# A change to a kernel

A Trainium2 kernel in raw Bass. Each change is traced through the code before it is run; then its result is given, and at the end why.

## The inputs

From the reference program:

~~~python
D_MODEL = 1024
BATCH = 1
SEQ = 256
DEPTH = 2
MIX_WIDTH = D_MODEL // 4
HEAD_DIM = 64
N_BRANCH = 4
A_WIDTH = MIX_WIDTH
A_GROUPS = A_WIDTH // HEAD_DIM
A_GROUP_DIM = A_WIDTH // A_GROUPS
A_CHUNK = 128
B_HEADS = MIX_WIDTH // HEAD_DIM
B_HEAD_DIM = HEAD_DIM
B_ROT_DIM = B_HEAD_DIM // 4
MOBA_BLOCK = 256
MOBA_TOPK = 3
MOBA_QBLK = 32
C_WIDTH = MIX_WIDTH
CONV_WIDTH = 3
D_HEADS = MIX_WIDTH // HEAD_DIM
D_NOPE = 64
D_ROPE = 32
D_V = 64
D_Q_LORA = 192
D_KV_LORA = 128
MLA_QBLK = 128
D_FF = 4 * D_MODEL
ROPE_THETA = 500000.0
NORM_EPS = 1e-6
SPLIT_SIZES = (A_WIDTH, A_WIDTH,
               B_HEADS * B_HEAD_DIM, B_HEADS * B_HEAD_DIM, B_HEADS * B_HEAD_DIM,
               C_WIDTH, C_WIDTH, C_WIDTH,
               D_Q_LORA, D_KV_LORA, D_ROPE,
               N_BRANCH * D_MODEL)
IN_COLS = (2 * A_WIDTH + 3 * B_HEADS * B_HEAD_DIM + 3 * C_WIDTH
           + D_Q_LORA + D_KV_LORA + D_ROPE + N_BRANCH * D_MODEL)
F32 = jnp.float32
def setup_inputs(seed: int = 0) -> dict:
    key = jax.random.key(seed)
    ks = jax.random.split(key, 20)
    L = DEPTH
    def nrm(k, shape, fan_in):
        return jax.random.normal(k, shape, F32) * (fan_in ** -0.5)
    def gain(k, shape):
        return 1.0 + 0.05 * jax.random.normal(k, shape, F32)
    return {
        'x': jax.random.normal(ks[0], (BATCH, SEQ, D_MODEL), F32),
        'g_pre_mix': gain(ks[1], (L, D_MODEL)),
        'w_in': nrm(ks[2], (L, D_MODEL, IN_COLS), D_MODEL),
        'a_ln_g': gain(ks[3], (L, A_WIDTH)),
        'a_ln_b': 0.02 * jax.random.normal(ks[4], (L, A_WIDTH), F32),
        'a_w_s': nrm(ks[5], (L, A_GROUPS, A_CHUNK, A_CHUNK), A_CHUNK),
        'a_b_s': gain(ks[6], (L, A_GROUPS, A_CHUNK)),
        'c_w_conv': nrm(ks[7], (L, CONV_WIDTH, C_WIDTH), CONV_WIDTH),
        'd_q_norm_g': gain(ks[8], (L, D_Q_LORA)),
        'd_w_uq': nrm(ks[9], (L, D_Q_LORA, D_HEADS, D_NOPE + D_ROPE), D_Q_LORA),
        'd_kv_norm_g': gain(ks[10], (L, D_KV_LORA)),
        'd_w_ukv': nrm(ks[11], (L, D_KV_LORA, D_HEADS, D_NOPE + D_V), D_KV_LORA),
        'w_branch': nrm(ks[12], (L, N_BRANCH, MIX_WIDTH, D_MODEL), MIX_WIDTH),
        'w_out': nrm(ks[13], (L, D_MODEL, D_MODEL), D_MODEL),
        'g_post_mix': gain(ks[14], (L, D_MODEL)),
        'g_pre_mlp': gain(ks[15], (L, D_MODEL)),
        'w_mlp_in': nrm(ks[16], (L, D_MODEL, D_FF), D_MODEL),
        'w_mlp_out': nrm(ks[17], (L, D_FF, D_MODEL), D_FF),
        'g_post_mlp': gain(ks[18], (L, D_MODEL)),
    }
def setup_inputs(seed=0):
    import zlib
    import numpy as np
    out = dict(_drawn_inputs(seed))
    spreads = {}
    factors = {'a_ln_g': 3.367, 'a_ln_b': 8.0, 'd_q_norm_g': 8.0, 'd_kv_norm_g': 4.335, 'a_b_s': 2.882}
    for name, (base, spread) in spreads.items():
        noise = np.random.default_rng([zlib.crc32(name.encode()), seed]).standard_normal(out[name].shape)
        drawn = base * np.exp(spread * noise) if base else spread * noise
        out[name] = __import__('jax').numpy.asarray(drawn.astype(out[name].dtype))
    for name, factor in factors.items():
        out[name] = (out[name] * factor).astype(out[name].dtype)
    return out
~~~

## The kernel

This version passes the check below. Parts that the changes do not touch are left out, as marked.

~~~python
from contextlib import ExitStack
import concourse.bass as bass
from concourse import mybir
F32 = mybir.dt.float32
F32R = mybir.dt.float32r
ALU = mybir.AluOpType
ACT = mybir.ActivationFunctionType
P = 128
NORM_EPS = 1e-6
LN_EPS = 1e-5
GELU_CUBE = 0.044715
GELU_SCALE = 0.7978845608028654
# ... lines 13 to 16 left out
def hybrid_trunk(nc: bass.Bass, x_in: bass.AP, g_pre_mix: bass.AP, w_in: bass.AP, a_ln_g: bass.AP,
# ... lines 18 to 22 left out
    L, D, _ = w_in.shape
    S = x_in.shape[1]
    T = S // P
    KT = D // P
    MIX = w_branch.shape[2]
    FT = MIX // P
    NB = w_branch.shape[1]
    HEADS, HD = MIX // 64, 64
    FF = w_mlp_in.shape[2]
    A_GROUPS = a_w_s.shape[1]
    D_IN = Q_LORA + KV_LORA + D_ROPE
    QK = D_NOPE + D_ROPE
    assert (T, KT, FT, NB, HEADS, A_GROUPS) == (2, 8, 2, 4, 4, 4)
    COL_AV, COL_C, COL_D = MIX, 5 * MIX, 8 * MIX
    COL_GATE = COL_D + D_IN
    CHUNK = 2048
    FFC = CHUNK // KT
    STEPS = FF // FFC
    C_D, C_FEAT, C_GATE, C_BRANCH, C_OUT, C_MLP = 4, 8, 12, 28, 32, 36
    CHUNKS = C_MLP + 2 * STEPS
    C_IN2, C_LOOP = C_MLP + 2, C_MLP + 4
# ... lines 44 to 50 stand in the diff
            return ctx.enter_context(nc.sbuf_tensor(name, shape, dt))[:]
        def sem(name):
            return ctx.enter_context(nc.semaphore(name))
        psum = ctx.enter_context(nc.psum_tensor("banks", [P, 8, 512], F32))[:]
        raw = sb("raw", [P, RAW, CHUNK // 2])
        w_hi = sb("w_hi", [P, RING, CHUNK], F32R)
        w_lo = sb("w_lo", [P, RING, CHUNK], F32R)
        x = sb("x", [P, T, D])
        xT_both = sb("xT_both", [P, KT, 2, S], F32R)
        xT_hi = xT_both[:, :, 0, :]
        xT_lo = xT_both[:, :, 1, :]
        brT_hi = sb("brT_hi", [P, NB * FT, S], F32R)
        brT_lo = sb("brT_lo", [P, NB * FT, S], F32R)
# ... lines 64 to 76 left out
        gate_th = sb("gate_th", [P, NB * 2 * KT * P])
        gate_v = gate_th.rearrange("p (i j n) -> p i j n", i=NB, j=4)
        th1 = gate_th[:, 2048:4096]
        th2 = gate_th[:, 4096:6144]
        th3 = gate_th[:, 6144:8192]
# ... lines 82 to 86 left out
        ln_g = th2[:, 1024:1280]
        ln_b = th2[:, 1280:1536]
        u2 = th2[:, 1536:2048]
        z = th3[:, 0:FT * (S + 2)].rearrange("p (f n) -> p f n", f=FT)
# ... lines 91 to 96 stand in the diff
        qTB = sb("qTB", [P, FT, S])
        kTB = sb("kTB", [P, FT, S])
        qTD = sb("qTD", [P, HEADS, S])
        kTD = sb("kTD", [P, HEADS, S])
# ... lines 101 to 105 left out
        vec_rows = sb("vec_rows", [9, P])
# ... lines 107 to 124 left out
        row_sum = sb("row_sum", [P, 2, T, HEADS])
        inv_sum = sb("inv_sum", [P, 2, T, HEADS])
        start_mark = sb("start_mark", [P, 3])
# ... lines 128 to 133 stand in the diff
        chunk_used = sem("chunk_used")
        x_landed = [sem(f"x_landed{i}") for i in range(2 * T)]
        tables_landed = sem("tables_landed")
# ... lines 137 to 143 left out
        side_landed = sem("side_landed")
        consts_ready = sem("consts_ready")
# ... lines 146 to 217 left out
        merged_ready = sem("merged_ready")
# ... lines 219 to 245 left out
        assert len(UNITS) == 16
# ... lines 247 to 251 left out
        PAIRS = STEPS // 2 - 2
# ... lines 253 to 258 left out
        def shape_of(c):
# ... lines 260 to 263 left out
            if c < C_BRANCH:
                return KT, 256
            if c < C_MLP:
                return 2, D
            return (KT, FFC) if c < C_IN2 or (c % 2 == 0 and c < CHUNKS - 3) else (2, D)
        def size_of(c):
            k, n = shape_of(c)
            return k * n
        def halves(c):
# ... lines 273 to 278 stand in the diff
        def both(c):
            return view(w_hi, c), view(w_lo, c)
        def nth(l, per_layer, i):
            return l * per_layer + i + 1
        def used(l, c):
            return nth(l, CHUNKS, c) + RING
        def split_done(l, c, i=0):
            return nth(l, HALVES, part_of(c, halves(c) - 1) + 8 * i) + 2 * RING
        def row_half(k, t, h):
            return 4 * k + 2 * t + h
        def hidden_slot(k):
            return 4 if k == STEPS - 1 else 2 * (k % 2)
        def columns(h):
            return slice(h * (D // 2), (h + 1) * (D // 2))
# ... lines 293 to 295 left out
        @block.sync
        def _(sp):
            def load(l, c, src, i=0):
                k, n = shape_of(c)
# ... lines 300 to 310 stand in the diff
                if l > 0:
                    sp.dma_start(gain_pre, g_pre_mix[l].partition_broadcast(P)).then_inc(gain_pre_landed, 16)
                for c in range(C_D):
# ... lines 314 to 320 stand in the diff
                    (vec_rows[0:6, :], c_w_conv[l].rearrange("k (f p) -> (k f) p", p=P)),
                    (vec_rows[6:7, :], d_q_norm_g[l, 0:P].unsqueeze(0)),
                    (vec_rows[7:8, 0:Q_LORA - P], d_q_norm_g[l, P:Q_LORA].unsqueeze(0)),
                    (vec_rows[8:9, :], d_kv_norm_g[l].unsqueeze(0)),
# ... lines 325 to 328 left out
                    (w_uq[0:Q_LORA - P, 1, :], d_w_uq[l, P:Q_LORA].rearrange("r h e -> r (h e)")),
                    (w_ukv, d_w_ukv[l].rearrange("r h e -> r (h e)")),
                ]
# ... lines 332 to 337 stand in the diff
                    k0 = 2 * (c - C_D)
                    load(l, c, w_in_v[l, :, k0:k0 + 2, COL_D:COL_D + D_IN])
                for c in range(C_FEAT, C_GATE):
                    col = COL_C + 256 * (c - C_FEAT) if c < C_GATE - 1 else 0
                    load(l, c, w_in_v[l, :, :, col:col + 256])
                sp.wait_ge(xn_ready, nth(l, 8, row_half(0, 1, 1)))
                sp.dma_start(gain_pre, g_pre_mlp[l].partition_broadcast(P)).then_inc(gain_pre_landed, 16)
                sp.dma_start(gain_post, g_post_mix[l].partition_broadcast(P)).then_inc(gain_post_landed, 16)
# ... lines 346 to 355 left out
                load(l, C_IN2, mlp_in_v[l, 2])
                load(l, C_LOOP - 1, mlp_out_v[l, 0])
                with sp.Fori(0, PAIRS) as i:
# ... lines 359 to 362 left out
                load(l, CHUNKS - 4, mlp_in_v[l, STEPS - 1])
                for k in range(STEPS - 3, STEPS):
                    load(l, CHUNKS - STEPS + k, mlp_out_v[l, k])
                sp.wait_ge(y_scaled, nth(l, 8, row_half(0, 1, 1)))
                sp.dma_start(gain_post, g_post_mlp[l].partition_broadcast(P)).then_inc(gain_post_landed, 16)
            for t in range(T):
                for h in range(2):
                    sp.wait_ge(x_updated, 8 + nth(L - 1, 8, row_half(1, t, h)))
                    sp.dma_start(out_v[t, :, columns(h)], x[:, t, columns(h)]).then_inc(stored, 16)
            sp.wait_ge(stored, 2 * 16 * T)
        @block.scalar
# ... lines 374 to 384 stand in the diff
            def x_squares(l, k, t):
                for h in range(2):
                    if k == 0:
# ... lines 388 to 393 left out
            def y_square(l, k, t, h):
                if t == T - 1 and h == 1:
                    act.wait_ge(chunk_used, used(l, (C_MLP if k == 0 else CHUNKS) - 1))
# ... lines 397 to 401 left out
            def xT_evacuate(l, k, t, blocks=range(2)):
                for b in blocks:
                    act.wait_ge(xT_psum, nth(l, 8, row_half(k, t, b)))
                    nc.scalar.copy(xT_hi[:, 4 * b:4 * b + 4, t * P:(t + 1) * P],
                                   psum[:, 4 + 2 * t + b, :].rearrange("p (k n) -> p k n", k=4)
                                   ).then_inc(xT_hi_ready, 1)
            def gate_tanh(l, g, t):
                if t == 0:
                    act.wait_ge(gate_psum, nth(l, 8, g))
                else:
                    act.wait_ge(chunk_used, used(l, C_GATE + 2 * g + 1))
                nc.scalar.activation(gate_v[:, g // 2, 2 * t + g % 2, :], psum[:, 6 + t, :], ACT.Tanh,
                                     scale=0.5).then_inc(gate_ready, 1)
            def merged_hi(l, t):
                for b in range(2):
                    act.wait_ge(mergedT_psum, nth(l, 4, 2 * t + b))
                    nc.scalar.activation(xT_hi[:, 4 * b:4 * b + 4, t * P:(t + 1) * P],
# ... lines 419 to 426 left out
            def head_copy(l, h):
                act.wait_ge(probsT_psum, nth(l, 8, h))
                nc.scalar.copy(probsT[:, h % 2, :], psum[:, 2, 0:3 * P]).then_inc(probsT_copied, 1)
            def branch_hi(l, i, src):
                nc.scalar.copy(brT_hi[:, FT * i:FT * i + FT, :].rearrange("p f n -> p (f n)"), src
                               ).then_inc(brT_hi_ready, 1)
            def side_step(l, s):
                if C_GATE < s <= C_BRANCH and (s - C_GATE) % 2 == 0:
                    gate_tanh(l, (s - C_GATE) // 2 - 1, 0)
                if s == 4:
                    act.wait_ge(vec_psum, nth(l, 1, 0))
                    nc.scalar.copy(vec_cols, psum[:, 6, 0:9]).then_inc(vec_copied, 1)
                    act.wait_ge(wsT_psum, nth(l, 1, 0))
                    nc.scalar.copy(w_sT.rearrange("p g t -> p (g t)"), psum[:, 7, :]).then_inc(wsT_copied, 1)
                    act.wait_ge(proj_copied, nth(l, 4, 3))
                    nc.scalar.activation(av_tmp, proj[:, :, 0:MIX], ACT.Square).then_inc(av_squared, 1)
                if s == 6:
                    act.wait_ge(av_inner, nth(l, 1, 0))
                    nc.scalar.activation(av_tmp, av_tmp, ACT.Tanh, scale=GELU_SCALE).then_inc(av_tanh, 1)
                    for n, dst in enumerate((qTB, kTB)):
                        act.wait_ge(qkTB_psum, nth(l, 2, n))
                        nc.scalar.copy(dst.rearrange("p f n -> p (f n)"), psum[:, 6 + n, :]).then_inc(qkTB_copied, 1)
                if s == 8:
                    act.wait_ge(chunk_used, used(l, C_FEAT - 1))
                    for t in range(T):
                        nc.scalar.copy(d_in[:, t, :], psum[:, 4 + t, 0:D_IN]).then_inc(d_in_copied, 1)
# ... lines 453 to 457 left out
                if s == 10:
                    act.wait_ge(d_latentT_psum, nth(l, 1, 0))
                    act.wait_ge(vec_copied, nth(l, 1, 0))
                    nc.scalar.activation(cqT[:, 0, :], psum[:, 4, 0:S], ACT.Copy, scale=vec_cols[:, 6:7])
                    nc.scalar.activation(ckvT, psum[:, 4, S:2 * S], ACT.Copy, scale=vec_cols[:, 8:9])
# ... lines 463 to 475 left out
                if s == 12:
                    act.wait_ge(chunk_used, used(l, C_GATE - 1))
# ... lines 478 to 481 left out
                if s in (13, 14):
                    for n in range(2):
                        j = 2 * (s - 13) + n
                        act.wait_ge(qkTD_psum, nth(l, 4, j))
                        dst = (qTD, kTD)[j // 2][0:QK, 2 * (j % 2):2 * (j % 2) + 2, :]
# ... lines 487 to 504 left out
            def proj_copy(l, g, t):
                if t == 0:
                    act.wait_ge(proj0_psum, nth(l, 2, g))
                else:
                    act.wait_ge(chunk_used, used(l, 2 * g + 1))
                nc.scalar.copy(proj[:, t, 512 * g:512 * g + 512], psum[:, 2 * t + g, :]).then_inc(proj_copied, 1)
            nc.scalar.dma_start(gain_rows, g_pre_mix[0].rearrange("(k p) -> k p", p=P)).then_inc(gain_rows_landed, 16)
            x_squares(0, 0, 0)
            for l in range(L):
# ... lines 514 to 567 left out
                split_half(l, C_IN2, 0)
                x_squares(l, 1, 1)
                split_half(l, C_IN2, 1)
                def hidden_copy(t):
                    if t == 0:
                        act.wait_ge(hidden0_psum, nth(l, 1, 0))
                    else:
                        act.wait_ge(chunk_used, used(l, C_MLP + 1))
                    nc.scalar.copy(hidden_rows[:, t, 0:2 * FFC], psum[:, 2 * t, :]).then_inc(hidden_copied, 1)
                hidden_copy(0)
                xT_evacuate(l, 1, 1)
                split(l, C_IN2 + 1)
                split(l, C_LOOP)
                hidden_copy(1)
                def hidden_hi(k):
# ... lines 583 to 585 left out
                    act.wait_ge(relu_ready, nth(l, STEPS, k))
                    nc.scalar.activation(brT_hi[:, 2 * k:2 * k + 2, :].rearrange("p f n -> p (f n)"),
                                         hidden_relu[:, k, :], ACT.Square).then_inc(hidden_hi_ready, 1)
                def hidden_copy_part(k, i=0):
                    act.wait_ge(chunk_used, used(l, C_MLP + 2 * k - (2 if k == STEPS - 1 else 1) + 4 * i))
                    act.wait_ge(relu_ready, nth(l, STEPS, k - 1 + 2 * i))
                    bank = 4 + 2 * (k % 2)
                    nc.scalar.copy(hidden_part.rearrange("p (f n) -> p f n", f=2), psum[:, bank:bank + 2, S:2 * S]
                                   ).then_inc(part_copied, 1)
                def hidden_round(k, i=0):
                    act.wait_ge(hidden_squared, nth(l, STEPS, k + 2 * i))
                    nc.scalar.copy(brT_hi[:, hidden_slot(k):hidden_slot(k) + 2, :].rearrange("p f n -> p (f n)"),
# ... lines 598 to 609 left out
                split(l, CHUNKS - 2)
                hidden_copy_part(STEPS - 2)
                hidden_round(STEPS - 2)
                split(l, CHUNKS - 1)
                hidden_copy_part(STEPS - 1)
                hidden_round(STEPS - 1)
# ... lines 616 to 627 left out
        def _(dve):
            v = nc.vector
            def split_half(l, c, h, i=0):
                q = part_of(c, h)
# ... lines 632 to 638 stand in the diff
                    split_half(l, c, h, i)
            def normalise(l, k, t):
                if (l, k) != (0, 0):
                    dve.wait_ge(gain_pre_landed, 16 * (2 * l + k))
# ... lines 643 to 647 left out
            def xT_evacuate(l, k, t, blocks=range(2)):
                for b in blocks:
                    dve.wait_ge(xT_hi_ready, nth(l, 8, row_half(k, t, b)))
                    cut = slice(t * P, (t + 1) * P)
                    v.tensor_tensor(xT_lo[:, 4 * b:4 * b + 4, cut],
                                    psum[:, 4 + 2 * t + b, :].rearrange("p (k n) -> p k n", k=4),
                                    xT_hi[:, 4 * b:4 * b + 4, cut].bitcast(F32), ALU.subtract
                                    ).then_inc(xT_lo_ready, 1)
            def normalise_first():
                dve.wait_ge(gain_cols_psum, 1)
                v.tensor_copy(gain_cols, psum[:, 2, 0:KT]).then_inc(gain_cols_ready, 1)
# ... lines 659 to 696 left out
            def head_mask(l, h):
                scale = -(float(HD) ** -0.5 if h < 4 else float(QK) ** -0.5)
                dve.wait_ge(scores_psum, nth(l, 8, h))
                bank = psum[:, h % 2, :]
                apart(dve)
                v.tensor_tensor_reduce(probs[:, h % 2, 0:P], bank[:, 0:P], causal[:, P:2 * P], scale, 3.0e38,
                                       ALU.add, ALU.min, neg_max[:, h % 2, 0:1]).then_inc(scores_masked, 1)
                v.tensor_tensor_reduce(probs[:, h % 2, P:3 * P], bank[:, P:3 * P], causal, scale, 3.0e38,
# ... lines 705 to 714 left out
            def branch_lo(l, i, order, src):
# ... lines 716 to 720 left out
            def side_step(l, s):
# ... lines 722 to 750 left out
                if s == 7:
# ... lines 752 to 757 left out
                    wide = [P, T, MIX]
                    v.tensor_tensor(av2, av2, ln_g.unsqueeze(1).broadcast_to(wide), ALU.mult).then_inc(ln_scaled, 1)
                    dve.wait_ge(ln_scaled, nth(l, 1, 0))
                    v.tensor_tensor(av2, av2, ln_b.unsqueeze(1).broadcast_to(wide), ALU.add).then_inc(ln_ready, 1)
# ... lines 762 to 769 left out
                if s == 11:
                    dve.wait_ge(chunk_used, used(l, C_FEAT + 2))
# ... lines 772 to 775 left out
                    v.tensor_tensor(z[:, :, 2:S + 2], conv, banks[2], ALU.mult).then_inc(z_ready, 1)
# ... lines 777 to 833 left out
            def gate_unit(l, n):
                i, t, h = UNITS[n]
                if n in FREES_CHUNK:
                    dve.wait_ge(chunk_used, used(l, C_BRANCH + i))
# ... lines 838 to 844 left out
            def add_last(l, t, h):
# ... lines 846 to 848 left out
                v.tensor_tensor(merged[:, j, :], merged[:, j, :], gate_v[:, 3, j, :], ALU.add
                                ).then_inc(merged_ready, 1)
            def merged_lo(l, t):
                for b in range(2):
                    dve.wait_ge(mergedT_hi_ready, nth(l, 4, 2 * t + b))
                    cut = slice(t * P, (t + 1) * P)
# ... lines 855 to 858 left out
            v.memset(start_mark[:, 0:1], 0.0).then_inc(lo_ready, 2 * RING)
            v.memset(start_mark[:, 1:2], 0.0).then_inc(chunk_used, RING)
            v.memset(start_mark[:, 2:3], 0.0).then_inc(x_updated, 8)
            for l in range(L):
# ... lines 863 to 936 left out
                def hidden_square(k, i=0):
                    if k >= 1:
                        dve.wait_ge(hidden_lo_ready, nth(l, STEPS, k - 1 + 2 * i))
                    if k >= 2:
                        dve.wait_ge(part_copied, nth(l, STEPS - 2, k - 2 + 2 * i))
                        bank = 4 + 2 * (k % 2)
# ... lines 943 to 945 left out
                    dve.wait_ge(relu_ready, nth(l, STEPS, k + 2 * i))
                    v.scalar_tensor_tensor(hidden_sq, hidden_relu[:, k % 2, :], 0.0, hidden_relu[:, k % 2, :],
                                           ALU.max, ALU.mult).then_inc(hidden_squared, 1)
                def hidden_low(k, i=0):
                    dve.wait_ge(hidden_squared, nth(l, STEPS, k + 2 * i))
                    dve.wait_ge(hidden_hi_ready, nth(l, STEPS, k + 2 * i))
# ... lines 952 to 991 left out
        def _(pool):
            g = nc.gpsimd
            sp_tables = rope_tables.rearrange("(t p) n -> p t n", p=P)
            g.memset(ident, 0.0).then_inc(consts_ready, 1)
            pool.wait_ge(consts_ready, 1)
            g.affine_select(out=ident, in_=ident, compare_op=ALU.not_equal, fill=1.0, base=0,
                            pattern=[[-1, P]], channel_multiplier=1).then_inc(consts_ready, 1)
            g.memset(causal, 0.0).then_inc(consts_ready, 1)
            g.memset(minus_half, -0.5).then_inc(consts_ready, 1)
            g.memset(vec_rows, 0.0).then_inc(consts_ready, 1)
            g.memset(norm_eps, NORM_EPS).then_inc(consts_ready, 1)
            g.memset(ln_eps, 4 * LN_EPS).then_inc(consts_ready, 1)
            pool.wait_ge(consts_ready, 7)
            g.affine_select(out=causal[:, P:2 * P], in_=causal[:, P:2 * P], compare_op=ALU.is_ge, fill=MASKED,
                            base=0, pattern=[[-1, P]], channel_multiplier=1).then_inc(consts_ready, 1)
# ... lines 1007 to 1045 left out
        def _(pe):
            def product(dst, lhs, rhs, first, last):
                (l_hi, l_lo), (r_hi, r_lo) = lhs, rhs
                nc.tensor.matmul(dst, l_hi, r_hi, start=first, stop=False)
                nc.tensor.matmul(dst, l_hi, r_lo, start=False, stop=False)
                return nc.tensor.matmul(dst, l_lo, r_hi, start=False, stop=last)
            def wait_chunk(l, c, i=0):
                pe.wait_ge(lo_ready, split_done(l, c, i))
            def transpose_x(l, k, t):
                for b in range(2):
                    pe.wait_ge(xn_ready, nth(l, 8, row_half(k, t, b)))
                    for j in range(4):
                        kt = 4 * b + j
                        last = nc.tensor.transpose(psum[:, 4 + 2 * t + b, j * P:(j + 1) * P],
                                                   xn[:, t, kt * P:(kt + 1) * P], ident)
                    last.then_inc(xT_psum, 1)
            def transpose_merged(l, t):
                for b in range(2):
                    pe.wait_ge(merged_ready, nth(l, 4, 2 * t + b))
# ... lines 1065 to 1068 left out
            def xT(kt, cut=slice(0, S)):
                return xT_hi[:, kt, cut], xT_lo[:, kt, cut]
            def tokens(t):
                return slice(t * P, (t + 1) * P)
            def feature_major(l, c, bank, f=None):
                hi, lo = both(c)
                for f in range(2) if f is None else (f,):
                    cut = slice(f * P, (f + 1) * P)
                    for kt in range(KT):
                        last = product(psum[:, bank, f * S:(f + 1) * S], (hi[:, kt, cut], lo[:, kt, cut]), xT(kt),
                                       kt == 0, kt == KT - 1)
                return last
            def feature_major_wide(l, c, bank, f):
                hi, lo = both(c)
                cut = slice(f * P, (f + 1) * P)
                for kt in range(KT):
                    wide = (psum[:, bank, :], hi[:, kt, cut], xT_both[:, kt, :, :].rearrange("p b n -> p (b n)"))
                    narrow = (psum[:, bank, 0:S], lo[:, kt, cut], xT_hi[:, kt, :])
                    if kt < KT - 1:
                        nc.tensor.matmul(*wide, start=kt == 0, stop=False)
                        nc.tensor.matmul(*narrow, start=False, stop=False)
                    else:
# ... lines 1091 to 1096 stand in the diff
            def hidden_transposes(l, t):
                pe.wait_ge(hidden_copied, nth(l, 2, t))
                for k in range(2):
                    for f in range(2):
                        last = nc.tensor.transpose(psum[:, 1 + 2 * k, f * S + t * P:f * S + (t + 1) * P],
# ... lines 1102 to 1104 left out
            def pair_scores(l, p):
# ... lines 1106 to 1113 left out
                for h in (2 * p, 2 * p + 1):
                    n = h % 4
                    part = slice(64 * (n % 2), 64 * (n % 2) + 64)
# ... lines 1117 to 1120 left out
                for h, (q, k) in enumerate(heads):
                    nc.tensor.matmul(psum[:, h, P:3 * P], q[:, P:S], k, start=True, stop=True
# ... lines 1123 to 1131 left out
            def pair_values(l, p):
# ... lines 1133 to 1138 left out
                bank = psum[:, (3, 5)[p // 2], f * S:(f + 1) * S]
                for t in range(T):
                    for h in range(2):
# ... lines 1142 to 1144 left out
                        last = nc.tensor.matmul(bank[64 * h:64 * h + 64, t * P:S], v, probsT[:, h, 2 * t * P:(2 + t) * P],
                                                start=t == 0, stop=t == 1)
                last.then_inc(attn_psum, 1)
            def side_after(l, c):
# ... lines 1149 to 1156 left out
                if c == 5:
                    pe.wait_ge(ropeB_ready, nth(l, 1, 0))
                    pe.wait_ge(wsT_copied, nth(l, 1, 0))
                    for n in range(2):
                        for f in range(FT):
                            for t in range(T):
                                o = MIX * (1 + n) + f * P
                                last = nc.tensor.transpose(psum[:, 6 + n, f * S + t * P:f * S + (t + 1) * P],
                                                           proj[:, t, o:o + P], ident)
                        last.then_inc(qkTB_psum, 1)
                if c == 9:
                    pe.wait_ge(d_normed, nth(l, 1, 0))
                    pe.wait_ge(ssD_ready, nth(l, 4, 3))
                    for t in range(T):
                        nc.tensor.transpose(psum[:, 4, t * P:(t + 1) * P], d_in[:, t, 0:P], ident)
                        nc.tensor.transpose(psum[:, 4, S + t * P:S + (t + 1) * P],
# ... lines 1173 to 1176 left out
                if c == 10:
# ... lines 1178 to 1181 left out
                    for t in range(T):
                        dst = psum[:, 4 + t, 0:HEADS * QK]
                        nc.tensor.matmul(dst, cqT[:, 0, tokens(t)], w_uq[:, 0, :], start=True, stop=False)
                        nc.tensor.matmul(dst, cqT[:, 1, tokens(t)], w_uq[:, 1, :], start=False, stop=True
                                         ).then_inc(qD_psum, 1)
                    for t in range(T):
                        nc.tensor.matmul(psum[:, 6 + t, :], ckvT[:, tokens(t)], w_ukv, start=True, stop=True
                                         ).then_inc(kvD_psum, 1)
                if c in (12, 13):
# ... lines 1191 to 1195 left out
                    src = (qD, kD)[n]
                    for b in range(2):
                        for j in range(2):
                            for t in range(T):
                                last = nc.tensor.transpose(psum[0:QK, 4 + b, j * S + t * P:j * S + (t + 1) * P],
                                                           src[:, t, 2 * b + j, :], ident)
                        last.then_inc(qkTD_psum, 1)
                if c == 14:
                    pe.wait_ge(ln_ready, nth(l, 1, 0))
                    pe.wait_ge(qkTD_copied, nth(l, 4, 3))
                    for g in range(A_GROUPS):
                        part = slice(64 * (g % 2), 64 * (g % 2) + 64)
                        for t in range(T):
                            o = (g // 2) * S + t * P
# ... lines 1210 to 1215 left out
                    head_transpose(l, c - 14)
                if c in (13, 15, 17, 19):
                    pair_scores(l, (c - 13) // 2)
# ... lines 1219 to 1225 stand in the diff
                        kt = 4 * h + j
                        last = nc.tensor.transpose(psum[:, 6 + h, j * P:(j + 1) * P],
                                                   gain_cols[:, kt:kt + 1].broadcast_to([P, P]), ident)
                    last.then_inc(gain_psum, 1)
# ... lines 1230 to 1238 stand in the diff
                    hi, lo = both(0)
                    dst = psum[:, 0, :]
                    pe.wait_ge(xT_hi_ready, 1)
                    pe.wait_ge(hi_ready, 1)
                    for kt in range(2):
                        nc.tensor.matmul(dst, xT_hi[:, kt, tokens(0)], hi[:, kt, :], start=kt == 0, stop=False)
                    pe.wait_ge(lo_ready, split_done(0, 0) - 1)
                    for kt in range(2):
                        nc.tensor.matmul(dst, xT_hi[:, kt, tokens(0)], lo[:, kt, :], start=False, stop=False)
                    pe.wait_ge(xT_lo_ready, 1)
                    for kt in range(2):
                        nc.tensor.matmul(dst, xT_lo[:, kt, tokens(0)], hi[:, kt, :], start=False, stop=False)
                for g, t in PROJ_ORDER:
                    for kh in range(2):
                        c = 2 * g + kh
                        if (l, c, t) == (0, 0, 0):
                            first_products()
# ... lines 1256 to 1262 stand in the diff
                            kt = 4 * kh + j
                            last = product(psum[:, 2 * t + g, :], xT(kt, tokens(t)), (hi[:, j, :], lo[:, j, :]),
                                           kt == 0, kt == KT - 1)
                        if t == 1:
                            last.then_inc(chunk_used, 1)
                        elif kh == 1:
                            last.then_inc(proj0_psum, 1)
                side_after(l, 3)
                for c in range(C_D, C_FEAT):
                    wait_chunk(l, c)
                    hi, lo = both(c)
                    for t in range(T):
                        for j in range(2):
                            kt = 2 * (c - C_D) + j
                            last = product(psum[:, 4 + t, 0:D_IN], xT(kt, tokens(t)), (hi[:, j, :], lo[:, j, :]),
                                           kt == 0, kt == KT - 1)
                    last.then_inc(chunk_used, 1)
                    side_after(l, c)
                pe.wait_ge(proj_copied, nth(l, 4, 3))
                for c in range(C_FEAT, C_GATE):
                    wait_chunk(l, c)
                    feature_major(l, c, c - C_FEAT).then_inc(chunk_used, 1)
                    side_after(l, c)
                pe.wait_ge(qkvD_copied, nth(l, 1, 0))
                for c in range(C_GATE, C_BRANCH):
                    g, kh = (c - C_GATE) // 2, (c - C_GATE) % 2
                    wait_chunk(l, c)
                    hi, lo = both(c)
                    for t in range(T):
                        if kh == 0 and g >= 1:
                            pe.wait_ge(gate_ready, nth(l, 16, 2 * (g - 1) + t))
                        for j in range(4):
                            kt = 4 * kh + j
                            last = product(psum[:, 6 + t, :], xT(kt, tokens(t)), (hi[:, j, :], lo[:, j, :]),
                                           kt == 0, kt == KT - 1)
                        if kh == 1 and t == 0:
                            last.then_inc(gate_psum, 1)
                    last.then_inc(chunk_used, 1)
                    side_after(l, c)
                for n, (i, t, h) in enumerate(UNITS):
# ... lines 1303 to 1309 left out
                    elif n >= 2:
                        pe.wait_ge(gate_ready, nth(l, 16, 12 + n))
                    hi, lo = both(c)
                    for kt in range(FT):
                        b = FT * i + kt
# ... lines 1315 to 1321 stand in the diff
                    for j in range(2):
                        kt = 2 * (c - C_OUT) + j
                        last = product(psum[:, 2 * t + h, :], xT(kt, tokens(t)),
                                       (hi[:, j, columns(h)], lo[:, j, columns(h)]), kt == 0, kt == KT - 1)
# ... lines 1326 to 1336 left out
                for c in range(C_OUT, C_MLP):
# ... lines 1338 to 1341 left out
                    for h in range(2):
                        last = output(l, c, 1, h)
                        if c == C_MLP - 1 and h == 0:
                            last.then_inc(y_psum, 1)
# ... lines 1346 to 1352 stand in the diff
                        hi, lo = both(C_MLP + k)
                        for kt in range(KT):
                            if k == 0 and kt % 4 == 0:
                                pe.wait_ge(xT_lo_ready, nth(l, 8, row_half(1, t, kt // 4)))
                            last = product(psum[:, 2 * t, k * FFC:(k + 1) * FFC], xT(kt, tokens(t)),
                                           (hi[:, kt, :], lo[:, kt, :]), kt == 0, kt == KT - 1)
                        if t == 1:
# ... lines 1360 to 1368 stand in the diff
                    wait_chunk(l, c, i)
                    pe.wait_ge(hidden_lo_ready, nth(l, STEPS, k + 2 * i))
                    if first:
                        pe.wait_ge(relu_ready, nth(l, STEPS, 1))
                    hi, lo = both(c)
                    for t in tiles:
                        for h in cols:
                            for j in range(2):
                                n = hidden_slot(k) + j
                                mm = product(psum[:, 2 * t + h, :],
                                             (brT_hi[:, n, tokens(t)], brT_lo[:, n, tokens(t)]),
                                             (hi[:, j, columns(h)], lo[:, j, columns(h)]),
                                             first and j == 0, last and j == 1)
                            if t == 1 and h == 1:
# ... lines 1383 to 1391 stand in the diff
                        pe.wait_ge(relu_ready, nth(l, STEPS, 1 + b + 2 * i))
                        mlp_in(3 + b, C_LOOP + 2 * b, i).then_inc(chunk_used, 1)
                        mlp_out(1 + b, C_LOOP + 2 * b + 1, i)
                pe.wait_ge(relu_ready, nth(l, STEPS, STEPS - 3))
                mlp_in(STEPS - 1, CHUNKS - 4).then_inc(chunk_used, 1)
                for t in range(T):
                    for k in range(STEPS - TAIL, STEPS - 1):
                        mlp_out(k, CHUNKS - STEPS + k, tiles=(t,))
                    mlp_out(STEPS - 1, CHUNKS - 1, last=True, tiles=(t,), cols=(0,))
                    if t == T - 1 and l + 1 < L:
                        transpose_x(l + 1, 0, 0)
                    mlp_out(STEPS - 1, CHUNKS - 1, last=True, tiles=(t,), cols=(1,))
# ... lines 1404 to 1432 left out
~~~

## The check

Each version is built for the chip and then run in the instruction-level simulator with its race detector on. The run must end, and the outputs must be finite and agree with the reference within bounds. A version can fail by a data race, a semaphore race, a deadlock, NaN or inf, wrong values, a read of memory that it has not written, or a refusal by the build. The simulator fills memory that was never written with NaN and refuses most reads of bytes that still belong to an earlier tile. The race detector takes semaphore waits and drains, with what follows from them, as order. Queue order serves between TensorE's matmuls and transposes, except in the row-tile case below; on another engine it does not order a compute instruction's write after an earlier compute instruction's read, whatever the distance. It also counts as data races, when nothing orders them, two engines on one PSUM bank and 32-partition quadrant, reads included; two matmuls from different row tiles of one tiling mode into one bank and quadrant; and two Pool instructions in which different Q7 cores both read or both write the same 16 partitions, the cores being counted from each operand's start partition. A wait on an engine's compute instruction covers its earlier compute instructions. Most reads of SBUF or PSUM bytes last written under another tensor's name are refused, padding included.

## Change 1, to the kernel above

~~~diff
--- before.py
+++ after.py
@@ -44,7 +44,9 @@
     RAW, RING = 4, 4
     ONE_LOAD = range(C_D, C_FEAT)
     HALVES = 2 * CHUNKS - len(ONE_LOAD)
-    assert CHUNKS % RING == 0 and HALVES % RAW == 0 and STEPS % 2 == 0
+    EARLY = range(4, 8)
+    ROUNDS = (HALVES - len(EARLY)) // RAW
+    assert CHUNKS % RING == 0 and (HALVES - len(EARLY)) % RAW == 0 and STEPS % 2 == 0
     CONSTS = 8
     with ExitStack() as ctx:
         def sb(name, shape, dt=F32):
@@ -91,6 +93,7 @@
         conv = th3[:, 516:1028].rearrange("p (f n) -> p f n", f=FT)
         u_tmp = th3[:, 1028:1540]
         a_out = u_tmp
+        early = [gate_th[:, o:o + CHUNK // 2] for o in (0, 1024, 6144, 7168)]
         av2 = sb("av2", [P, T, MIX])
         av_tmp = sb("av_tmp", [P, T, MIX])
         vD = sb("vD", [P, T, HEADS * D_V])
@@ -128,6 +131,7 @@
         gain_rows = av_tmp[0:KT, 0, 0:P]
         gain_cols = sb("gain_cols", [P, KT])
         x_scratch = proj[:, 0, :]
+        early_landed = [sem(f"early_landed{s}") for s in range(len(EARLY))]
         raw_landed = [sem(f"raw_landed{s}") for s in range(RAW)]
         hi_ready = sem("hi_ready")
         lo_ready = sem("lo_ready")
@@ -273,6 +277,17 @@
             return 1 if c in ONE_LOAD else 2
         def part_of(c, h):
             return 2 * c + h - len([n for n in ONE_LOAD if n < c])
+        def in_ring(q):
+            return q if q < EARLY[0] else q - len(EARLY)
+        def out_of_ring(r):
+            return r if r < EARLY[0] else r + len(EARLY)
+        def raw_of(q):
+            return early[q - EARLY[0]] if q in EARLY else raw[:, in_ring(q) % RAW, :]
+        def landed(l, q, i=0):
+            if q in EARLY:
+                return early_landed[q - EARLY[0]], 16 * (l + 1)
+            r = in_ring(q)
+            return raw_landed[r % RAW], 16 * (l * ROUNDS + i * (8 // RAW) + r // RAW + 1)
         def view(buf, c):
             k, n = shape_of(c)
             return buf[:, c % RING, 0:k * n].rearrange("p (k n) -> p k n", k=k)
@@ -300,11 +315,14 @@
                 m = k // halves(c)
                 for h in range(halves(c)):
                     q = part_of(c, h)
-                    sp.wait_ge(lo_ready, nth(l, HALVES, q + 8 * i) + 2 * RING - RAW)
+                    if q not in EARLY:
+                        sp.wait_ge(lo_ready, nth(l, HALVES, out_of_ring(in_ring(q) - RAW) + 8 * i) + 2 * RING)
+                    elif l > 0:
+                        sp.wait_ge(merged_ready, nth(l - 1, 4, 3))
                     if c == C_GATE - 1:
                         apart(sp)
-                    dst = raw[:, q % RAW, 0:m * n].rearrange("p (k n) -> p k n", k=m)
-                    sp.dma_start(dst, src[:, h * m:(h + 1) * m, :]).then_inc(raw_landed[q % RAW], 16)
+                    dst = raw_of(q)[:, 0:m * n].rearrange("p (k n) -> p k n", k=m)
+                    sp.dma_start(dst, src[:, h * m:(h + 1) * m, :]).then_inc(landed(l, q)[0], 16)
             for h in range(2):
                 sp.dma_start(x[:, 0, columns(h)], x_v[0, :, columns(h)]).then_inc(x_landed[h], 16)
             for l in range(L):
@@ -314,7 +332,7 @@
                     g, kh = c // 2, c % 2
                     col = COL_AV + 512 * g
                     load(l, c, w_in_v[l, :, 4 * kh:4 * kh + 4, col:col + 512])
-                    if l == 0 and c == 1:
+                    if l == 0 and c == 2:
                         for h in range(2):
                             sp.dma_start(x[:, 1, columns(h)], x_v[1, :, columns(h)]).then_inc(x_landed[2 + h], 16)
                 side = [
@@ -332,6 +350,7 @@
                 for g in range(A_GROUPS):
                     half = 64 * (g % 2)
                     side.append((bias_s[half:half + 64, g // 2, :], a_b_s[l, g].partition_broadcast(64)))
+                sp.wait_ge(consts_ready, CONSTS)
                 for dst, src in side:
                     sp.dma_start(dst, src).then_inc(side_landed, 16)
                 for c in range(C_D, C_FEAT):
@@ -374,11 +393,11 @@
         def _(act):
             def split_half(l, c, h, i=0):
                 q = part_of(c, h)
-                act.wait_ge(raw_landed[q % RAW], 16 * (l * (HALVES // RAW) + i * (8 // RAW) + q // RAW + 1))
+                act.wait_ge(*landed(l, q, i))
                 if h == 0:
                     act.wait_ge(chunk_used, nth(l, CHUNKS, c + 4 * i))
                 n = size_of(c) // halves(c)
-                nc.scalar.copy(w_hi[:, c % RING, h * n:(h + 1) * n], raw[:, q % RAW, 0:n]).then_inc(hi_ready, 1)
+                nc.scalar.copy(w_hi[:, c % RING, h * n:(h + 1) * n], raw_of(q)[:, 0:n]).then_inc(hi_ready, 1)
             def split(l, c, i=0):
                 for h in range(halves(c)):
                     split_half(l, c, h, i)
@@ -632,7 +651,7 @@
                 dve.wait_ge(hi_ready, nth(l, HALVES, q + 8 * i))
                 n = size_of(c) // halves(c)
                 cut = slice(h * n, (h + 1) * n)
-                v.tensor_tensor(w_lo[:, c % RING, cut], raw[:, q % RAW, 0:n],
+                v.tensor_tensor(w_lo[:, c % RING, cut], raw_of(q)[:, 0:n],
                                 w_hi[:, c % RING, cut].bitcast(F32), ALU.subtract).then_inc(lo_ready, 1)
             def split(l, c, i=0):
                 for h in range(halves(c)):
@@ -1091,6 +1110,25 @@
                         nc.tensor.matmul(*narrow, start=False, stop=False)
                         last = nc.tensor.matmul(*wide, start=False, stop=True)
                 return last
+            def wide_pair(dst, hi, lo, kt, token=slice(0, S), first=False, last=False):
+                wide = (dst.rearrange("p (b n) -> p b n", b=2)[:, :, token], hi, xT_both[:, kt, :, token])
+                narrow = (dst[:, token], lo, xT_hi[:, kt, token])
+                if not last:
+                    nc.tensor.matmul(*wide, start=first, stop=False)
+                    return nc.tensor.matmul(*narrow, start=False, stop=False)
+                nc.tensor.matmul(*narrow, start=False, stop=False)
+                return nc.tensor.matmul(*wide, start=False, stop=True)
+            def feature_major_begun(l, c, bank, f):
+                hi, lo = both(c)
+                for kt in range(KT // 2):
+                    wide_pair(psum[:, bank, :], hi[:, kt, f * P:(f + 1) * P], lo[:, kt, f * P:(f + 1) * P], kt,
+                              tokens(0), first=kt == 0)
+            def feature_major_rest(l, c, bank, f):
+                hi, lo = both(c)
+                for kt in range(KT):
+                    last = wide_pair(psum[:, bank, :], hi[:, kt, f * P:(f + 1) * P], lo[:, kt, f * P:(f + 1) * P], kt,
+                                     tokens(1) if kt < KT // 2 else slice(0, S), last=kt == KT - 1)
+                return last
             def keep_warm(n):
                 for _ in range(n):
                     nc.tensor.transpose(psum[:, 3, 0:P], ident, ident)
@@ -1219,7 +1257,7 @@
             def spread_gains():
                 pe.wait_ge(gain_rows_landed, 16)
                 nc.tensor.transpose(psum[:, 2, 0:KT], gain_rows, ident[0:KT, 0:KT]).then_inc(gain_cols_psum, 1)
-                keep_warm(3)
+                keep_warm(2)
                 pe.wait_ge(gain_cols_ready, 1)
                 for h in range(2):
                     for j in range(4):
@@ -1230,9 +1268,9 @@
             pe.wait_ge(consts_ready, 2)
             for l in range(L):
                 if l == 0:
-                    keep_warm(8)
+                    keep_warm(5)
                     spread_gains()
-                    keep_warm(5)
+                    keep_warm(6)
                     pe.wait_ge(consts_ready, CONSTS)
                     transpose_x(l, 0, 0)
                 def first_products():
@@ -1256,7 +1294,7 @@
                         pe.wait_ge(xT_lo_ready, nth(l, 8, row_half(0, t, kh)))
                         hi, lo = both(c)
                         for j in range(2 if (l, c, t) == (0, 0, 0) else 0, 4):
-                            if (c, t, j) == (3, 0, 2 if l == 0 else 0):
+                            if (c, t, j) == (3, 0, 2 if l == 0 else 2):
                                 transpose_x(l, 0, 1)
                             if t == 0 and j % 2 == 0:
                                 pe.wait_ge(lo_ready, split_done(l, c) - 1 + j // 2)
@@ -1315,7 +1353,7 @@
                         last = product(psum[:, 4 + n % 4, :], (brT_hi[:, b, tokens(t)], brT_lo[:, b, tokens(t)]),
                                        (hi[:, kt, columns(h)], lo[:, kt, columns(h)]), kt == 0, kt == FT - 1)
                     last.then_inc(chunk_used if n in FREES_CHUNK else unit_psum, 1)
-                    if n == 13:
+                    if n == 14:
                         transpose_merged(l, 0)
                 def output(l, c, t, h):
                     hi, lo = both(c)
@@ -1346,7 +1384,10 @@
                     last.then_inc(chunk_used, 1)
                 for t in range(T):
                     if t == 1:
+                        pe.wait_ge(lo_ready, split_done(l, C_IN2) - 1)
+                        feature_major_begun(l, C_IN2, 4, 0)
                         transpose_x(l, 1, 1)
+                        feature_major_begun(l, C_IN2, 5, 1)
                         hidden_transposes(l, 0)
                     for k in range(2):
                         wait_chunk(l, C_MLP + k)
@@ -1360,9 +1401,9 @@
                             last.then_inc(chunk_used, 1)
                     if t == 0:
                         last.then_inc(hidden0_psum, 1)
-                def mlp_in(k, c, i=0, f=None):
+                def mlp_in(k, c, i=0):
                     wait_chunk(l, c, i)
-                    for n in range(2) if f is None else (f,):
+                    for n in range(2):
                         last = feature_major_wide(l, c, 4 + 2 * (k % 2) + n, n)
                     return last
                 def mlp_out(k, c, i=0, first=False, last=False, tiles=range(T), cols=range(2)):
@@ -1383,9 +1424,10 @@
                                 mm.then_inc(chunk_used, 1)
                             elif last:
                                 mm.then_inc(y_psum, 1)
-                mlp_in(2, C_IN2, f=0)
+                wait_chunk(l, C_IN2)
+                feature_major_rest(l, C_IN2, 4, 0)
                 hidden_transposes(l, 1)
-                mlp_in(2, C_IN2, f=1).then_inc(chunk_used, 1)
+                feature_major_rest(l, C_IN2, 5, 1).then_inc(chunk_used, 1)
                 mlp_out(0, C_LOOP - 1, first=True)
                 with pe.Fori(0, PAIRS) as i:
                     for b in range(2):
~~~

### Trace

1. The hunks in order.
   - Constants: `EARLY = range(4, 8)`, `ROUNDS`, and a new assertion.
   - `early`: four 1024-column views of `gate_th`, at 0, 1024, 6144 and 7168.
   - Four `early_landed` semaphores.
   - `in_ring`, `out_of_ring`, `raw_of` and `landed` renumber the raw ring.
   - `load`: new waits, destination and semaphore.
   - The second half of `x` loads after chunk 2 instead of chunk 1.
   - The side loads wait on `consts_ready`.
   - ACT's `split_half` uses `landed` and `raw_of`, DVE's uses `raw_of`.
   - PE gains `wide_pair`, `feature_major_begun` and `feature_major_rest`.
   - `keep_warm` counts change, in bank 3.
   - `transpose_x(l, 0, 1)` moves for l > 0, and `transpose_merged(l, 0)` moves from n = 13 to n = 14.
   - The third MLP input product starts early in banks 4 and 5. `mlp_in` loses `f`.

2. Sizes. FF = 4096 and KT = 8 give FFC = 256, STEPS = 16, CHUNKS = 36 + 32 = 68. HALVES = 136 - 4 = 132, ROUNDS = 128 / 4 = 32, so the assertion holds. Parts 4 to 7 are `part_of(2,0)` to `part_of(3,1)`, chunks 2 and 3. Each half is 4 x 512 / 2 chunks' worth: chunk shape (4, 512) is 2048 columns, half 1024, which fills an early view. `gate_th` has 4 * 2 * 8 * 128 = 8192 columns, so the last view ends exactly at 8192. No new SBUF is taken.

3. Ring waits. For q = 0..3 at l = 0, `in_ring - 4` is -4..-1, and the wait is q - 3 + 8 = 5..8. The starting mark gives `lo_ready` 8, so all pass. At l = 1 the value is 132 + q - 3 + 8, met when part 128 + q of layer 0 is done. That part has ring index 124 + q, slot q, so it is the slot's last user. For q = 8, r = 4, the wait names part 0; for q = 12, r = 8, it names part 8. Each is the previous user of its slot. In the loop, +8 parts per trip shifts both by the same amount.

4. Landing counts. Slot 0 gets ring indices 0, 4, ..., 124 per layer: 32 loads. `landed` gives 16 for q = 0, 32 for q = 8, 512 for q = 128, then 528 for layer 1's q = 0. Each loop trip adds 8 / 4 = 2 rounds. An early semaphore has one load a layer and waits for 16, then 32. Can two loads on one semaphore be in flight together? A slot's reload waits for the `lo_ready` of its prior part, and DVE reaches that only through `hi_ready` and the landing wait. Closed.

5. Early buffers against gates. At layer 0 there is no wait, and none of the printed lines uses these columns before. At layer 1 SP waits `merged_ready` for 4. The fourth increment comes from `add_last`, reading `gate_v[:, 3, j, :]`; DVE's gate reads come earlier and a wait on an instruction covers its earlier ones. ACT's tanh writes precede those reads. Could later writes meet unread early data? Tanh into `gate_v` waits `gate_psum`, after PE has waited for chunks 2 and 3 through `lo_ready`, which also follows the ACT reads through `hi_ready`. The `z` write at s == 11 waits for `chunk_used` of chunk C_FEAT + 2, so it is ordered after DVE's own earlier read too. Writers of `conv`, of `u_tmp` and of the two pad columns of `z` are in lines left out, as are any other aliases of `gate_th` in lines 82 to 86.

6. Side loads. The former waits of parts 4 to 7 brought `lo_ready` order before `vec_rows` was overwritten. Does its Pool memset still come first? The five memsets after `ident`'s, plus the two `affine_select`, make 8 = CONSTS, and `sp.wait_ge(consts_ready, CONSTS)` covers them. At layer 1 the loads of parts 0 to 3 still wait for layer 0's parts 128 to 131, long after the mixer's readers of `vec_rows`, `w_ukv` and `ln_g`; splitting chunk 67 needs chunk 63 used, an MLP chunk. Printed destinations close; lines 325 to 328 are unseen.

7. SP progress. In layer 0, parts 0 to 3 and 4 to 7 issue without blocking, with x's second half between chunks 2 and 3. Chunk 4 (part 8) waits for part 0's split. Of SP's loads, that needs only x's first tile and chunk 0 on any later path, so no cycle appears.

8. The transpose move. For l = 1, PE now waits for the first half of chunk 3 before transposing tile 1. This is the same place as layer 0's. A deadlock would need ACT or DVE to evacuate tile 1 before splitting chunk 3's first half in layer 1; that order is in lines 514 to 567 and 863 to 936. `transpose_merged` only moves later: unit 14 writes bank 6 and waits on gate work for an earlier unit, while `merged_ready` has more time to arrive. Its banks are left out.

9. Early products, availability. `feature_major_begun` uses kt 0..3 with f slices of C_IN2. The wait `split_done(l, C_IN2) - 1` is its first half, columns 0..1023 = kt 0..3 of 256. ACT runs `split_half(l, C_IN2, 0)` before `x_squares(l, 1, 1)` and far before `xT_evacuate(l, 1, 1)`. The chunk slot needs chunk 34 used, which the output products have already released. DVE's place is unseen.

10. Early products, banks. Banks 4 and 5 held tile 0's transposes. The t == 0 pass waits `xT_lo_ready` for blocks 0 and 1; DVE's subtraction is the last reader and follows ACT's `xT_hi_ready`. So bank 4 is free, and bank 5 likewise. `transpose_x(l, 1, 1)` writes banks 6 and 7, `hidden_transposes` banks 1 and 3, and the MLP product banks 0 and 2. None clears bits in 4 or 5.

11. Accumulation. The first wide matmul with start writes columns 0:128 and 256:384 of bank 4. The Trainium skill's PSUM page says first_mm clears the bits of the whole 2 KiB bank in the written quadrants. In `rest`, kt 0..3 with tokens(1) writes 128:256 and 384:512, whose bits are clear: kt 0 overwrites, kt 1 adds. The narrow product follows in 128:256, now set. kt 4..7 covers all 512 and adds. Each token half gets kt 0..7 once of hi*hi, hi*lo and lo*hi. The output layout (hi part 0:256, lo part 256:512) equals `feature_major_wide`'s. Operand shapes match: [P, 2, 128] on both sides, within one bank.

12. Before `rest`, the t == 1 pass has waited for both blocks of tile 1's `xT_lo`, and `wait_chunk(l, C_IN2)` gives the second half. The last matmul increments `chunk_used` once, as before. The remaining `mlp_in` calls pass no `f`.

13. `keep_warm` writes bank 3 before any projection there; counts alter only time.

14. Weighing: no printed line gives a fault. The riskiest new access is the layer-1 DMA into `gate_th`, closed for the gates by `sp.wait_ge(merged_ready, nth(l - 1, 4, 3))`. The residue is an unseen user of those columns, or an unseen split order. The forecast is a pass.

Verdict before the run: it passes the check (chance of passing: 75 in 100).

### Result

The version passed the check. It also gave the right result on a Trainium2 chip.

## Why change 1 passed

A near version failed with a data race:

~~~text
RaceCondition: Single-core race (core 0)
WRITE(vec_rows) without proper synchronization with prior op WRITE(vec_rows) which is Pool instruction #10, but this WRITE is only synchronized with Pool instructions through #4. The current op is SDMA packets on HWDGE queue of SP (qSPDynamicHW) engines 0,1,2,3,4,5 (#12 on engine 0).
Prior Instruction I-2724 :  PL Memset out=[dt.float32@vec_rows_set:[[128, 9], [1, 128]]] mode=Const constant=0  update:S[consts_ready]++1
[cut]
~~~

From that version to this one:

~~~diff
--- before.py
+++ after.py
@@ -351,4 +351,5 @@
                     half = 64 * (g % 2)
                     side.append((bias_s[half:half + 64, g // 2, :], a_b_s[l, g].partition_broadcast(64)))
+                sp.wait_ge(consts_ready, CONSTS)
                 for dst, src in side:
                     sp.dma_start(dst, src).then_inc(side_landed, 16)
~~~

The place most easily broken is the first overwrite of `vec_rows`. Pool clears it with `g.memset(vec_rows, 0.0)`, and SP later loads `c_w_conv` into `vec_rows[0:6, :]`. Before the change, the loads of parts 4 to 7 in layer 0 waited for `lo_ready` 9 to 12, so for real DVE splits. DVE's own link to Pool is likely in left-out lines.

With `EARLY`, those four loads have no wait in layer 0. Parts 0 to 3 need only 5 to 8, which the start mark of `2 * RING` supplies. SP can therefore reach the side loads with no order after the memset.

The near version lacked only `sp.wait_ge(consts_ready, CONSTS)`. Its message names the pair: I-2724, the `vec_rows` Memset, and an SP DMA write "only synchronized with Pool instructions through #4", while the memset is #10. Engines 0 to 5 fit the six-row `c_w_conv` load. The rule is the checker's, from the message: two writes need an order.

`CONSTS` is 8, and Pool makes 8 increments: six memsets and two `affine_select`. The wait therefore covers the memset of `vec_rows`. The early buffers are guarded separately by `merged_ready` of 4 before layer 1 reloads them.

The trace in hindsight. The forecast was right. Step 6 decided it, naming the lost `lo_ready` order and the line that replaces it. One count there is false: "The five memsets after `ident`'s, plus the two `affine_select`, make 8". Those are 7; `ident`'s own memset is the eighth.
Step 8's "waits on gate work for an earlier unit" is a guess: for n = 14 the printed `nth(l, 16, 12 + n)` would be 27 in layer 0, against 16 per layer, so a left-out branch must apply.
Steps 5, 6, 8 and 9 also left open other users of `gate_th`, the unseen side loads, the ACT and DVE split order in layer 1 and the place of DVE's split. The pass settles these for the checker; the separate chip run gave the right result.

To carry over. When a change removes the waits of some loads on a queue, check every later DMA on that queue that relied on them, first of all one that overwrites a buffer another engine initialised. Count the increments of the semaphore that replaces them up to that initialising write.
